# A change to a kernel

A Trainium2 kernel in raw Bass. Each change is traced through the code before it is run; then its result is given, and at the end why.

## The inputs

From the reference program:

~~~python
D_MODEL = 1024
BATCH = 1
SEQ = 256
DEPTH = 2
HEAD_DIM = 64
ROT_DIM = HEAD_DIM // 4
ROPE_THETA = 500000.0
EPS = 1e-6
Q_BLOCK = 128
A_HEADS = 4
IDX_HEADS = 8
IDX_DIM = 64
INDEX_TOPK = 256
B_HEADS = 4
MOBA_BLOCK = 256
MOBA_TOPK = 3
MOBA_Q_CHUNK = 16
C_HEADS = 4
C_VDIM = 2 * HEAD_DIM
D_FF = 2816
WIDTH_A = A_HEADS * HEAD_DIM
WIDTH_B = B_HEADS * HEAD_DIM
WIDTH_C = C_HEADS * C_VDIM
MIX_WIDTH = WIDTH_A + WIDTH_B + WIDTH_C
IN_SPLITS = (A_HEADS * HEAD_DIM, HEAD_DIM, HEAD_DIM, IDX_HEADS * IDX_DIM, IDX_DIM, IDX_HEADS,
             B_HEADS * HEAD_DIM, B_HEADS * HEAD_DIM, B_HEADS * HEAD_DIM,
             C_HEADS * 2 * HEAD_DIM, C_HEADS * 2 * HEAD_DIM, C_HEADS * C_VDIM,
             D_MODEL, D_MODEL, D_MODEL)
IN_WIDTH = sum(IN_SPLITS)
SSD_EXPAND = 2
SSD_D_INNER = SSD_EXPAND * D_MODEL
SSD_HEAD_DIM = 64
SSD_HEADS = SSD_D_INNER // SSD_HEAD_DIM
SSD_GROUPS = 4
SSD_HPG = SSD_HEADS // SSD_GROUPS
SSD_STATE = 128
SSD_CONV = 4
SSD_CHUNK = 128
def setup_inputs(seed=0):
    out = dict(first_inputs(seed))
    for name, value in second_inputs(seed + 1).items():
        if name != "x":
            out[name + "_2"] = value
    return out
def setup_inputs(seed=0):
    import zlib
    import numpy as np
    out = dict(_drawn_inputs(seed))
    spreads = {}
    factors = {'diff_subln_g': 3.215,
     'ln_ffn1_2': 5.673,
     'ln_mix_2': 3.231,
     'conv_b_2': 4.037,
     'ssd_norm_2': 19.364,
     'q_lora_norm_2': 8.0,
     'kv_lora_norm_2': 8.0,
     'q_norm_2': 8.0,
     'k_norm_2': 8.0,
     'ln_ffn2_2': 6.806,
     'd_skip_2': 8.0}
    for name, (base, spread) in spreads.items():
        noise = np.random.default_rng([zlib.crc32(name.encode()), seed]).standard_normal(out[name].shape)
        drawn = base * np.exp(spread * noise) if base else spread * noise
        out[name] = __import__('jax').numpy.asarray(drawn.astype(out[name].dtype))
    for name, factor in factors.items():
        out[name] = (out[name] * factor).astype(out[name].dtype)
    return out
~~~

## The kernel

This version passes the check below. Parts that the changes do not touch are left out, as marked.

~~~python
import math
import numpy as np
import concourse.bass as bass
from concourse import mybir
from contextlib import ExitStack
F32 = mybir.dt.float32
I32 = mybir.dt.int32
ALU = mybir.AluOpType
ACT = mybir.ActivationFunctionType
AX = mybir.AxisListType
P = 128
SEQ, D, DEPTH, FF = 256, 1024, 2, 2816
TT = SEQ // P
KD = D // P
KF = FF // P
# ... lines 16 to 18 left out
RAW, SPLIT, CHUNK = 3, 3, 2048
R32 = mybir.dt.float32r
HD = 64
# ... lines 22 to 36 left out
C_ID, C_TRI, C_MASK, C_KEEP, C_FREQ, C_END = 0, 128, 256, 384, 512, 552
# ... lines 38 to 51 left out
def build_program(nc, t, out):
    ctx = ExitStack()
    with ctx:
        def sb(name, shape, dt=F32):
            return ctx.enter_context(nc.sbuf_tensor(name, shape, dt))
        sems = []
        def sem(name):
            s = ctx.enter_context(nc.semaphore(name))
            sems.append(s)
            return s
        x = sb("x", [P, TT, D])
        h_hi = sb("h_hi", [P, KD, SEQ], R32)
        h_lo = sb("h_lo", [P, KD, SEQ], R32)
# ... lines 65 to 71 left out
        rows = sb("rows", [P, 2, P])
        cols = sb("cols", [P, 2, P])
        vecs = sb("vecs", [P, 800])
        junk = sb("junk", [P, D])
        stat = sb("stat", [P, 256])
# ... lines 77 to 80 left out
        psum = ctx.enter_context(nc.psum_tensor("banks", [P, 8, 512], F32))
# ... lines 82 to 84 left out
        ident, tri = const[:, C_ID:C_TRI], const[:, C_TRI:C_MASK]
# ... lines 86 to 89 left out
        landed = [sem(f"landed{i}") for i in range(RAW)]
        hi_made = sem("hi_made")
        lo_made = {"V": sem("lo_by_vector"), "G": sem("lo_by_gpsimd")}
        chunk_read = sem("chunk_read")
        filled = [sem(f"filled{i}") for i in range(8)]
        bank_read = [sem(f"bank_read{i}") for i in range(8)]
        params = sem("params")
        first_gains = sem("first_gains")
        v_step = sem("v_step")
        squares = sem("squares")
        rstd_made = sem("rstd_made")
        scores_made = sem("scores_made")
        probs_made = sem("probs_made")
        mixed_made = sem("mixed_made")
        io = sem("io")
        laid = sem("laid")
        rope_args = sem("rope_args")
        rope_sines = sem("rope_sines")
        gates_done = sem("gates_done")
        params2 = sem("params2")
        conv_sums = sem("conv_sums")
        convolved = sem("convolved")
        x_weighed = sem("x_weighed")
        segments = sem("segments")
        decays = sem("decays")
        maps_made = sem("maps_made")
# ... lines 116 to 121 stand in the diff
        assert numbers == list(range(numbers[0], numbers[0] + len(numbers)))
        def clear_all():
            nc.sync.sem_clear(range(numbers[0], numbers[-1] + 1))
            nc.all_engine_barrier()
        class Chain:
            def __init__(self, eng, s):
                self.eng, self.s, self.n = eng, s, 0
            def link(self, ins):
                self.n += 1
                ins.then_inc(self.s, 1)
                self.eng.wait_ge(self.s, self.n)
            def link_read(self, ins, read):
                ins.then_inc(read[0], 1)
                self.eng.wait_ge(*read)
        class Banks:
            def __init__(self, makers):
                self.n, self.at, self.next = [0] * 8, {}, {"g": 0, "a": 0}
                self.makers = makers
# ... lines 140 to 145 stand in the diff
                    bank = self.next[pool] + (0 if pool == "g" else 4)
                    self.next[pool] = (self.next[pool] + 1) % 4
                if self.n[bank]:
                    pe.wait_ge(bank_read[bank], self.n[bank])
                self.n[bank] += 1
                assert name not in self.at, name
                self.at[name] = bank, self.n[bank], len(self.through)
                return psum[:, bank, :], filled[bank]
            def was_read(self, eng, name):
                eng.wait_ge(bank_read[self.at[name][0]], self.at[name][1])
            def was_filled(self, eng, name):
                eng.wait_ge(filled[self.at[name][0]], self.at[name][1])
        def group(w, l, kt, c0, n):
            kc = CHUNK // n if kt * n > CHUNK else kt
            kc = {5: 4, 10: 8}.get(kc, kc)
            rows_ = w[l].rearrange("o (k p) n -> p (o k) n", p=P)
            return [(rows_[:, k:k + kc, c0:c0 + n], kc, n) for k in range(0, kt, kc)]
        def stream(sp, banks, chunks, vectors):
            for c, (src, kc, n) in enumerate(chunks):
                if 0 <= c - 5 < len(vectors):
                    to, small, done = vectors[c - 5]
                    sp.dma_start(to, small).then_inc(done, 16)
                if c >= RAW:
                    sp.wait_ge(*banks.lo[c - RAW])
                sp.dma_start(raw[:, c % RAW, 0:kc * n].rearrange("p (k n) -> p k n", n=n),
                             src).then_inc(landed[c % RAW], 16)
        def second_parts(eng, banks, chunks, c):
            _, kc, n = chunks[c]
            eng.wait_ge(hi_made, c + 1)
            eng.tensor_tensor(w_lo[:, c % SPLIT, 0:kc * n], raw[:, c % RAW, 0:kc * n],
                              w_hi[:, c % SPLIT, 0:kc * n].bitcast(F32), ALU.subtract).then_inc(banks.lo[c][0], 1)
# ... lines 177 to 180 left out
        class Split:
# ... lines 182 to 184 left out
            def upto(self, last):
                while self.c <= min(last, len(self.chunks) - 1):
                    c = self.c
                    _, kc, n = self.chunks[c]
                    if self.first:
                        self.eng.wait_ge(landed[c % RAW], 16 * (c // RAW + 1))
                        if c >= SPLIT:
                            self.eng.wait_ge(*self.banks.through[c - SPLIT])
                        self.eng.activation(w_hi[:, c % SPLIT, 0:kc * n], raw[:, c % RAW, 0:kc * n],
                                            ACT.Copy).then_inc(hi_made, 1)
# ... lines 195 to 197 left out
            def read(self, name):
                bank, n, c = self.banks.at[name]
                self.upto(c + self.ahead)
                self.eng.wait_ge(filled[bank], n)
                return psum[:, bank, :], (bank_read[bank], n)
# ... lines 203 to 207 left out
            def was_read(self, name):
                self.before(name)
                self.banks.was_read(self.eng, name)
        def take(pe, banks, chunks):
            c = banks.chunks
            banks.chunks += 1
            _, kc, n = chunks[c]
            pe.wait_ge(*banks.lo[c])
            view = lambda w: w[:, c % SPLIT, 0:kc * n].rearrange("p (k n) -> p k n", n=n)
            return view(w_hi), view(w_lo), kc, n
        def mul(pe, ps, lhs, rhs, first, last):
            (ah, al), (bh, bl) = lhs, rhs
            pe.matmul(ps, al, bh, start=first, stop=False)
            pe.matmul(ps, ah, bl, start=False, stop=False)
            return pe.matmul(ps, ah, bh, start=False, stop=last)
        def chunk_done(banks, mm, name):
            if name:
                bank, n, c = banks.at[name]
                mm.then_inc(filled[bank], 1)
                banks.through.append((filled[bank], n))
                banks.at[name] = bank, n, len(banks.through)
            else:
# ... lines 230 to 236 stand in the diff
                if k0 == 0:
                    ps = [banks.begin(pe, f"{name}.{i}")[0] for i in range(TT)]
                for i in range(TT):
                    for k in range(kc):
                        if ready and i == 0:
                            ready(k0 + k)
                        tok = slice(i * P, (i + 1) * P)
                        mm = mul(pe, ps[i][:, 0:n], (lhs[0][:, k0 + k, tok], lhs[1][:, k0 + k, tok]),
                                 (wh[:, k, :], wl[:, k, :]), k0 + k == 0, k0 + k == kt - 1)
                    if i < TT - 1 and k0 + kc == kt:
# ... lines 247 to 252 stand in the diff
                chunk_done(banks, mm, f"{name}.{TT - 1}" if k0 == kt else None)
                yield
# ... lines 255 to 281 stand in the diff
            for a, tile in enumerate(tiles):
                for i in range(TT):
                    n = tile(i).shape[1]
                    mm = pe.transpose(ps[0:n, a * SEQ + i * P:a * SEQ + (i + 1) * P], tile(i), ident)
            mm.then_inc(done, 1)
        def split_turned(sp_, v, name, hi, lo, k, gain=None):
            ps, read = sp_.read(name)
            dve = sp_.eng
            if gain is None:
                o = lambda d: d[:, k:k + 2, :].rearrange("p a b -> p (a b)")
                v.link(dve.tensor_copy(o(hi), ps))
                dve.tensor_tensor(o(lo), ps, o(hi).bitcast(F32), ALU.subtract).then_inc(read[0], 1)
            else:
                for a in range(2):
                    v.link(dve.tensor_scalar(hi[:, k + a, :], ps[:, a * SEQ:(a + 1) * SEQ], gain(k + a), None, ALU.mult))
                for a in range(2):
# ... lines 298 to 317 stand in the diff
            v.link(dve.tensor_scalar(hv, ss, scale, EPS, ALU.mult, ALU.add))
            v.link(dve.tensor_scalar(out_.bitcast(I32), hv.bitcast(I32), -0.5, 1597463007.0, ALU.mult, ALU.add))
            v.link(dve.tensor_scalar(hv, hv, -0.5, None, ALU.mult))
            for _ in range(3):
                v.link(dve.tensor_tensor(y2, out_, out_, ALU.mult))
                v.link(dve.tensor_tensor(y2, y2, hv, ALU.mult))
# ... lines 324 to 342 stand in the diff
                    banks.was_read(pe, f"hT{n}.{k // 2}")
            return ready
        FG = [(c0, min(512, FF - c0)) for c0 in range(0, FF, 512)]
        act_hi = place("act_hi", 0, KF, SEQ, dt=R32)
        act_lo = place("act_lo", KF * SEQ, KF, SEQ, dt=R32)
        sg = place("sg", 2 * KF * SEQ, 2, TT, 512)
        act_tok = place("act_tok", 2 * KF * SEQ + 2048, 2, TT, 512)
        def ffn_chunks(gate, up, down, l, first):
            (g, gc), (u, uc) = gate, up
            found = []
            for c0, n in FG:
                found += group(g, l, KD, gc + c0, n) + group(u, l, KD, uc + c0, n)
            if first:
# ... lines 356 to 363 stand in the diff
                    if q == 0:
                        for i in range(TT):
                            banks.was_read(pe, f"up{f}.{j}.{i}")
# ... lines 367 to 373 stand in the diff
            late = len(FG) - 1
            def ready(k):
                if k % 2 == 0 and k < 4 * late:
# ... lines 377 to 383 stand in the diff
        def ffn_act(spa, banks, f, n):
            act = spa.eng
            spa.before(f"hT{n}.3")
            act.wait_ge(rstd_made, n + 1)
            for j, (c0, width) in enumerate(FG):
                for i in range(TT):
                    ps, read = spa.read(f"gate{f}.{j}.{i}")
                    if j >= 2:
                        spa.was_read(f"up{f}.{j - 2}.{i}")
                    act.activation(sg[:, j % 2, i, 0:width], ps[:, 0:width], ACT.Silu,
                                   scale=rstd[:, i:i + 1]).then_inc(read[0], 1)
# ... lines 395 to 421 left out
        def scores_pe(pe, banks, s, step):
            for u, pairs in enumerate(step.maps):
                ps, done = banks.begin(pe, f"sc{s}.{u}", bank=4 + u)
                for m, (q, k) in enumerate(pairs):
                    mm = pe.matmul(ps[:, 0:step.keys], q[:, step.i * P:(step.i + 1) * P],
                                   k[:, 0:step.keys], start=m == 0, stop=m == len(pairs) - 1)
                mm.then_inc(done, 1)
        def turn_pe(pe, banks, s, step):
# ... lines 430 to 433 left out
            ps, done = banks.begin(pe, f"tp{s}", bank=6)
            for u in range(len(step.values)):
                for j in range(step.i + 1):
                    mm = pe.transpose(ps[:, u * SEQ + j * P:u * SEQ + (j + 1) * P],
                                      bufs.p[:, s % 2, u, j * P:(j + 1) * P], ident)
            mm.then_inc(done, 1)
        def values_pe(pe, banks, s, step):
            banks.was_read(pe, f"tp{s}")
            ps, done = banks.begin(pe, f"pv{s}", bank=7)
            for u, value in enumerate(step.values):
                for j in range(step.i + 1):
                    rhs = value(j)
                    n = rhs.shape[1]
                    mm = pe.matmul(ps[:, u * n:(u + 1) * n], bufs.pT[:, s % 2, u, j * P:(j + 1) * P], rhs,
                                   start=j == 0, stop=j == step.i)
            mm.then_inc(done, 1)
        def scores_dve(spv, v, banks, s, step):
            dve = spv.eng
            to = bufs.p[:, s % 2, :, 0:step.keys]
            for u in range(2):
# ... lines 454 to 456 left out
                dve.scalar_tensor_tensor(to[:, u, :], ps[:, 0:step.keys], step.scale, step.bias,
                                         ALU.mult, ALU.add).then_inc(read[0], 1)
            for u in range(2):
                banks.was_read(dve, f"sc{s}.{u}")
            dve.tensor_reduce(soft[:, s, 0:2], to, AX.X, ALU.max, negate=True).then_inc(scores_made, 1)
        def probs_act(spa, s, step):
# ... lines 463 to 465 left out
            for u in range(2):
                to = bufs.p[:, s % 2, u, 0:step.keys]
                ins = act.activation(to, to, ACT.Exp, bias=soft[:, s, u:u + 1], accum_out=soft[:, s, 2 + u:3 + u])
            ins.then_inc(probs_made, 1)
        def mixed_dve(spv, v, s, step):
# ... lines 471 to 473 left out
            if step.combined:
# ... lines 475 to 477 left out
                dve.scalar_tensor_tensor(a, b, soft[:, s, 6:7], a, ALU.mult, ALU.add).then_inc(mixed_made, 1)
        def turned_act(spa, banks, s, step):
# ... lines 480 to 483 left out
            spa.eng.activation(bufs.pT[:, s % 2, 0:n, 0:step.keys],
                               ps.rearrange("p (u k) -> p u k", u=2)[:, 0:n, 0:step.keys], ACT.Copy).then_inc(read[0], 1)
        def values_dve(spv, banks, s, step):
            ps, read = spv.read(f"pv{s}")
            for u, to in enumerate(step.to):
                n = to.shape[1]
                ins = spv.eng.tensor_scalar(to, ps[:, u * n:(u + 1) * n], soft[:, s, 4 + u:5 + u], None, ALU.mult)
            ins.then_inc(read[0], 1)
# ... lines 492 to 502 left out
        def rotate(v, x1, x2, to1, to2, nh, half, f0, tmp):
# ... lines 504 to 506 left out
            for n, (a, b) in enumerate(((x1, c), (x2, s), (x2, c), (x1, s))):
                ins = dve.tensor_tensor(tmp[n], a, b, ALU.mult)
                v.n += 1
                ins.then_inc(v_step, 1)
# ... lines 511 to 513 left out
        def copied(eng, to, ps, i, read):
            return eng.activation(to, ps, ACT.Copy, scale=rstd[:, i:i + 1]).then_inc(read[0], 1)
# ... lines 516 to 577 left out
        QK = ([columns(QA), columns(QA + P), lambda i: twice[:, 0, i, :], lambda i: twice[:, 1, i, :]]
              + [columns(QI + P * j) for j in range(4)] + [columns(QB + P * j) for j in range(4)]
              + [columns(QC + P * j) for j in range(8)])
# ... lines 581 to 589 stand in the diff
            for j in range(3):
                main(j)
            for j in range(4):
                turn_qk(j, 1)
            main(3)
            for j in range(4):
                banks.was_read(pe, f"tr{j}")
            for i in range(TT):
                for p in range(4):
                    for u in range(2):
                        ps, done = banks.begin(pe, f"ix{i}{p}{u}", bank=4 + 2 * (p % 2) + u)
                        pe.matmul(ps[:, 0:(i + 1) * P], qk(4 + p, HD * u)[:, i * P:(i + 1) * P],
                                  qk(3, HD * u)[:, 0:(i + 1) * P], start=True, stop=True).then_inc(done, 1)
# ... lines 603 to 630 left out
            def ready(first):
                def wait(k):
                    if k % 2 == 0:
                        banks.was_read(pe, f"oT{(first + k) // 2}")
                return wait
            o = lambda k: (o_hi[:, k:k + 4, :], o_lo[:, k:k + 4, :])
            finish(deep(pe, banks, chunks, "ya", o(0), 2, 0, ready(0)))
            finish(deep(pe, banks, chunks, "yb", o(2), 2, 4, ready(2)))
            pe.wait_ge(laid, 4)
            for j in (2, 3):
                turn_o(j, j - 2)
            finish(deep(pe, banks, chunks, "yc", o(4), 4, 0, ready(4)))
            pe.wait_ge(merged_made, 1)
# ... lines 644 to 650 stand in the diff
                c0, n = MG[j]
                for i in range(TT):
                    ps, read = spa.read(f"pj{j}.{i}")
                    copied(act, proj[:, i, c0:c0 + n], ps[:, 0:n], i, read)
            def turned(js):
                for j in js:
                    ps, read = spa.read(f"tr{j}")
                    act.activation(qkT[:, 2 * j:2 * j + 2, :].rearrange("p a b -> p (a b)"), ps, ACT.Copy).then_inc(read[0], 1)
            def gate(j):
# ... lines 660 to 666 left out
            act.activation(stat[:, 10:12], stat[:, 10:12], ACT.Exp).then_inc(act_vec, 1)
# ... lines 668 to 842 left out
        m2_hi = place("m2_hi", 14528, KD, SEQ, dt=R32)
        m2_lo = place("m2_lo", 16576, KD, SEQ, dt=R32)
# ... lines 845 to 857 left out
        XB = (4, 5, 0, 1, 2, 3)
# ... lines 859 to 881 left out
        def rows2(l):
            found = []
            for m, r0, name in ((0, 8, "ln_mix_2"), (0, 16, "ln_ffn2_2"), (0, 24, "conv_w_2"),
# ... lines 885 to 887 left out
                found.append((rows[r0:r0 + src.shape[0], m, :], src, params))
# ... lines 889 to 897 left out
                                      [o2[:, i, P * (2 * p + u):P * (2 * p + u + 1)] for u in range(2)],
                                      SQ2, causal(i)))
            return found
# ... lines 901 to 908 stand in the diff
                        for i in range(TT):
                            banks.was_read(pe, f"xb{p}.{i}")
                    turn(pe, banks, f"xbT{p}.{q}", [lambda i, k=k: xbc_tok[:, p % 2, i, k * P:(k + 1) * P]
                                                    for k in (2 * q, 2 * q + 1)])
            def turn_x(g):
                pe.wait_ge(convolved, g + 3)
                for j in range(TT):
                    ps, done = banks.begin(pe, f"xs{g}{j}", "a")
                    for k in range(4):
                        mm = pe.transpose(ps[:, k * P:(k + 1) * P], xbcT[:, 4 * g + k, j * P:(j + 1) * P], ident)
                    mm.then_inc(done, 1)
            for p in range(6):
# ... lines 921 to 923 left out
                if p == 2:
                    pe.wait_ge(laid, 1)
                    ps, done = banks.begin(pe, "acum", "a")
                    for j in range(TT):
                        pe.matmul(ps[:, 32 * j:32 * j + 32], tri, dta[:, j, :], start=True, stop=True)
                    pe.matmul(ps[:, 64:96], ones[:, :], dta[:, 0, :], start=True, stop=True).then_inc(done, 1)
                if p == 4:
                    pe.wait_ge(convolved, 2)
                    for j in range(TT):
                        ps, done = banks.begin(pe, f"cb{j}", "a")
                        for g in range(GROUPS):
                            tok = slice(j * P, (j + 1) * P)
                            mm = pe.matmul(ps[:, g * P:(g + 1) * P], xbcT[:, 16 + g, tok], xbcT[:, 20 + g, tok],
                                           start=True, stop=True)
                        mm.then_inc(done, 1)
                    ps, done = banks.begin(pe, "Bt", "a")
                    for g in range(GROUPS):
                        mm = pe.transpose(ps[:, g * P:(g + 1) * P], xbcT[:, 16 + g, 0:P], ident)
                    mm.then_inc(done, 1)
# ... lines 943 to 947 left out
            def state_of(g):
# ... lines 949 to 951 left out
                ps, done = banks.begin(pe, f"st{g}", "a")
                pe.matmul(ps, B_tok[:, g * P:(g + 1) * P], x_state[:, g % 2, :], start=True, stop=True).then_inc(done, 1)
            def off_of(g):
                banks.was_read(pe, f"st{g}")
                ps, done = banks.begin(pe, f"of{g}", "a")
                pe.matmul(ps, xbcT[:, 20 + g, P:SEQ], state[:, g % 2, :], start=True, stop=True).then_inc(done, 1)
# ... lines 958 to 976 left out
            for s in range(n + 2):
                if s < n:
                    g, j, hh = SCAN[s]
                    ps, done = banks.begin(pe, f"R{s}", bank=4 + s % 2)
                    for q in range(4):
                        head = 8 * g + 4 * hh + q
                        mm = pe.matmul(ps[:, q * P:(q + 1) * P], dta[:, j, head:head + 1].broadcast_to([P, P]), tri,
                                       start=True, stop=True)
                    mm.then_inc(done, 1)
# ... lines 986 to 990 left out
                if s >= 2:
                    g, j, hh = SCAN[s - 2]
                    pe.wait_ge(maps_made, s - 1)
                    ps, done = banks.begin(pe, f"dg{s - 2}", bank=6 + s % 2)
                    for q in range(4):
                        c0 = HD * (8 * g + 4 * hh + q)
                        mm = pe.matmul(ps[:, q * HD:(q + 1) * HD], maps_of(s - 2)[:, q, :], xdt[:, j, c0:c0 + HD],
                                       start=True, stop=True)
                    mm.then_inc(done, 1)
# ... lines 1000 to 1010 left out
            finish(deep(pe, banks, chunks, "so", (y_hi, y_lo), KI2,
                        ready=lambda k: banks.was_read(pe, f"yT{k // 2}")))
# ... lines 1013 to 1024 left out
            for s in range(STEPS2 + 2):
                if s < STEPS2:
                    scores_pe(pe, banks, s, steps[s])
                    if s % 2 == 0:
                        next(gate_steps[s // 2])
                    else:
                        finish(gate_steps[s // 2])
# ... lines 1032 to 1035 left out
            for s in (STEPS2 - 2, STEPS2 - 1):
                banks.was_read(pe, f"pv{s}")
            for j in range(4):
                turn(pe, banks, f"oT{j}", [lambda i, k=k: o2[:, i, k * P:(k + 1) * P] for k in (2 * j, 2 * j + 1)])
            finish(deep(pe, banks, chunks, "ym", (o2_hi, o2_lo), KD, ready=lambda k: banks.was_read(pe, f"oT{k // 2}")))
# ... lines 1041 to 1047 stand in the diff
                spa.before(f"xbT{j}.1")
                act.wait_ge(conv_sums, j + 1)
                to = xbcT[:, 4 * XB[j]:4 * XB[j] + 4, :].rearrange("p a b -> p (a b)")
                act.activation(to, to, ACT.Silu).then_inc(convolved, 1)
# ... lines 1052 to 1056 left out
            narrow("m0", 0, 512)
            act.wait_ge(vec_act, 1)
            act.activation(decay[:, 0, 0, 0:64], decay[:, 0, 0, 0:64], ACT.Exp, scale=-1.0)
            act.activation(ALOG, ALOG, ACT.Exp).then_inc(act_vec, 1)
            for p in range(6):
# ... lines 1062 to 1071 left out
                if p == 4:
                    ps, read = spa.read("Bt")
                    act.activation(B_tok[:, :], ps, ACT.Copy).then_inc(read[0], 1)
# ... lines 1075 to 1077 left out
            for g in range(GROUPS):
# ... lines 1079 to 1081 left out
                act.activation(state[:, g % 2, :], ps, ACT.Copy).then_inc(read[0], 1)
# ... lines 1083 to 1093 left out
            for j in range(3):
# ... lines 1095 to 1097 left out
                act.activation(q2[:, 0, 512 * j:512 * j + 512], ps, ACT.Copy, scale=rstd_q[:, 0:1]).then_inc(read[0], 1)
            spa.before("uq2.1")
            act.wait_ge(gated, 4)
            for i in range(TT):
                for half in range(2):
                    act.wait_ge(squares, 4 + 2 * i + half)
                    act.activation(junk[:, :], y[:, i, D * half:D * half + D], ACT.Square,
                                   accum_out=stat[:, 144 + 2 * i + half:145 + 2 * i + half]).then_inc(squares, 1)
            for j in range(4):
                ps, read = spa.read(f"kv{j}.0")
                act.activation(kv2[:, 0, 512 * j:512 * j + 512], ps, ACT.Copy, scale=rstd_kv[:, 0:1]).then_inc(read[0], 1)
            for m, to in enumerate((qT2, kT2)):
                for p in range(6):
                    ps, read = spa.read(f"qk{m}{p}")
                    act.activation(to[:, 2 * p:2 * p + 2, :].rearrange("p a b -> p (a b)"), ps, ACT.Copy).then_inc(read[0], 1)
# ... lines 1113 to 1128 left out
        def z_silu(spa, banks, z):
            for i in range(TT):
# ... lines 1131 to 1133 left out
                spa.eng.activation(xdt[:, i, 512 * z:512 * z + 512], ps, ACT.Silu, scale=rstd[:, i:i + 1]).then_inc(read[0], 1)
        def mix2_dve(spv, v, banks):
# ... lines 1136 to 1272 left out
            dve.wait_ge(squares, 8)
# ... lines 1274 to 1343 left out
        with nc.Block() as block:
# ... lines 1345 to 1352 left out
            def _(act):
                act.wait_ge(rope_args, 1)
                act.activation(rope[:, 1, :, :].rearrange("p a b -> p (a b)"), ang, ACT.Sin).then_inc(rope_sines, 1)
                act.activation(sn, ang, ACT.Sin, scale=0.5).then_inc(rope_sines, 1)
            @block.vector
            def _(dve):
# ... lines 1359 to 1369 left out
                v.link(dve.tensor_scalar(turns, ang, 1.0 / (2 * math.pi), 12582912.0, ALU.mult, ALU.add))
                v.link(dve.tensor_scalar(turns, turns, 12582912.0, None, ALU.subtract))
# ... lines 1372 to 1374 left out
                for c in (c1, c2, c3):
                    v.link(dve.scalar_tensor_tensor(ang, turns, -c, ang, ALU.mult, ALU.add))
                dve.tensor_scalar(ang, ang, 3.1415925, -3.1415925, ALU.min, ALU.max).then_inc(rope_args, 1)
                dve.wait_ge(rope_sines, 2)
                v.link(dve.tensor_tensor(sn, sn, sn, ALU.mult))
                v.link(dve.tensor_scalar(rope[:, 0, :, :].rearrange("p a b -> p (a b)"), sn, -2.0, 1.0, ALU.mult, ALU.add))
        clear_all()
        def gain(n):
            return lambda k: cols[:, 0, n * KD + k:n * KD + k + 1]
        def ffn_makers(chunks):
            return ["GV"[c > 1 and c % 2 == 0] for c in range(len(chunks))]
        def mixer_makers(chunks):
            return ["G"] * len(chunks)
        with nc.Fori(0, DEPTH) as layer:
            l = bass.ds(layer, 1)
            ffn_w = [[(t["ffn_w_gate"][:, f], 0), (t["ffn_w_up"][:, f], 0), t["ffn_w_down"][:, f]] for f in range(2)]
            ffns, mixer = [ffn_chunks(*w, l, f == 0) for f, w in enumerate(ffn_w)], mix1_chunks(l)
            chunks = ffns[0] + mixer + ffns[1]
            banks = Banks(ffn_makers(ffns[0]) + mixer_makers(mixer) + ffn_makers(ffns[1]))
            with nc.Block() as block:
                @block.tensor
                def _(pe):
                    norm_pe(pe, banks, 0)
# ... lines 1398 to 1408 stand in the diff
                    sp.dma_start(rows[0:24, 0, :],
                                 t["norm_g"][l].rearrange("o n (k p) -> (o n k) p", p=P)).then_inc(first_gains, 16)
# ... lines 1411 to 1413 left out
                    gpsimd_parts(pool, banks, chunks)
                @block.scalar
# ... lines 1416 to 1426 stand in the diff
                def _(dve):
                    v = Chain(dve, v_step)
                    spv = Split(dve, banks, chunks, False)
                    ps, read = spv.read("gains")
                    v.link_read(dve.tensor_copy(cols[:, 0, 0:24], ps[:, 0:24]), read)
                    norm_dve(spv, v, banks, 0, gain(0))
                    ffn_dve(spv, v, banks, 0)
                    norm_dve(spv, v, banks, 1, gain(1), "down0", 0.5)
# ... lines 1435 to 1441 stand in the diff
        with nc.Fori(0, DEPTH) as layer:
            l = bass.ds(layer, 1)
            ffn1_w = ((t["ffn1_w13_2"], 0), (t["ffn1_w13_2"], FF), t["ffn1_w2_2"])
            ffn2_w = ((t["ffn2_w13_2"], 0), (t["ffn2_w13_2"], FF), t["ffn2_w2_2"])
            ffns, mixer = [ffn_chunks(*w, l, f == 0) for f, w in enumerate((ffn1_w, ffn2_w))], mix2_chunks(l)
            chunks = ffns[0] + mixer + ffns[1]
            banks = Banks(ffn_makers(ffns[0]) + mixer_makers(mixer) + ffn_makers(ffns[1]))
            with nc.Block() as block:
                @block.tensor
                def _(pe):
                    norm_pe(pe, banks, 0)
# ... lines 1453 to 1467 stand in the diff
                    sp.dma_start(rows[0:KD, 0, :],
                                 t["ln_ffn1_2"][l].rearrange("o (k p) -> (o k) p", p=P)).then_inc(first_gains, 16)
# ... lines 1470 to 1472 left out
                    gpsimd_parts(pool, banks, chunks)
                @block.scalar
# ... lines 1475 to 1485 stand in the diff
                def _(dve):
                    v = Chain(dve, v_step)
                    spv = Split(dve, banks, chunks, False)
                    ps, read = spv.read("gains")
                    v.link_read(dve.tensor_copy(cols[:, 0, 0:KD], ps[:, 0:KD]), read)
                    norm_dve(spv, v, banks, 0, gain(0))
                    ffn_dve(spv, v, banks, 0)
                    for m, n in enumerate((120, 46)):
                        ps, read = spv.read(f"gains{m}")
                        v.link_read(dve.tensor_copy(cols[:, m, 0:n], ps[:, 0:n]), read)
                    norm_dve(spv, v, banks, 1, gain(1), "down0", 0.5)
# ... lines 1497 to 1503 stand in the diff
            @block.sync
            def _(sp):
# ... lines 1506 to 1521 left out
~~~

## The check

Each version is built for the chip and then run in the instruction-level simulator with its race detector on. The run must end, and the outputs must be finite and agree with the reference within bounds. A version can fail by a data race, a semaphore race, a deadlock, NaN or inf, wrong values, a read of memory that it has not written, or a refusal by the build. The simulator fills memory that was never written with NaN and refuses most reads of bytes that still belong to an earlier tile. The race detector takes semaphore waits and drains, with what follows from them, as order. Queue order serves between TensorE's matmuls and transposes, except in the row-tile case below; on another engine it does not order a compute instruction's write after an earlier compute instruction's read, whatever the distance. It also counts as data races, when nothing orders them, two engines on one PSUM bank and 32-partition quadrant, reads included; two matmuls from different row tiles of one tiling mode into one bank and quadrant; and two Pool instructions in which different Q7 cores both read or both write the same 16 partitions, the cores being counted from each operand's start partition. A wait on an engine's compute instruction covers its earlier compute instructions. Most reads of SBUF or PSUM bytes last written under another tensor's name are refused, padding included.

## Change 1, to the kernel above

~~~diff
--- before.py
+++ after.py
@@ -116,6 +116,7 @@
         gated = sem("gated")
         top_used = sem("top_used")
         merged_made = sem("merged_made")
+        turned_high = sem("turned_high")
         act_vec = sem("act_vec")
         vec_act = sem("vec_act")
         numbers = [s.num for s in sems]
@@ -140,6 +141,7 @@
                 self.lo = [(lo_made[m], makers[:c + 1].count(m)) for c, m in enumerate(makers)]
                 self.chunks = 0
                 self.partly = 0
+                self.highs, self.high_at = 0, {}
                 self.through = []
             def begin(self, pe, name, pool="g", bank=None):
                 if bank is None:
@@ -230,7 +232,7 @@
                 mm.then_inc(chunk_read, 1)
                 banks.partly += 1
                 banks.through.append((chunk_read, banks.partly))
-        def product(pe, banks, chunks, name, lhs, kt, ready=None, halves=False):
+        def product(pe, banks, chunks, name, lhs, kt, ready=None, halves=False, between=None):
             k0 = 0
             while k0 < kt:
                 wh, wl, kc, n = take(pe, banks, chunks)
@@ -247,6 +249,8 @@
                         bank = banks.at[f"{name}.{i}"]
                         banks.at[f"{name}.{i}"] = bank[0], bank[1], len(banks.through)
                         mm.then_inc(filled[bank[0]], 1)
+                    if between and k0 == i == 0:
+                        between()
                     if halves and i < TT - 1:
                         yield
                 k0 += kc
@@ -255,27 +259,39 @@
         def finish(steps):
             for _ in steps:
                 pass
-        def deep(pe, banks, chunks, name, lhs, kt, bank0=0, ready=None):
+        def deep(pe, banks, chunks, name, lhs, kt, bank0=0, ready=None, between=None):
+            def part(chunk, k0, half):
+                wh, wl = chunk
+                for i in range(TT):
+                    for k in range(2):
+                        if ready and half == 0 and i == 0:
+                            ready(k0 + k)
+                        tok, to = slice(i * P, (i + 1) * P), slice(half * 512, half * 512 + 512)
+                        mm = mul(pe, psum[:, bank0 + 2 * half + i, :],
+                                 (lhs[0][:, k0 + k, tok], lhs[1][:, k0 + k, tok]),
+                                 (wh[:, k, to], wl[:, k, to]), k0 + k == 0, k0 + k == kt - 1)
+                    if k0 + 2 == kt and (half, i) != (1, TT - 1):
+                        at = banks.at[f"{name}.{i}{half}"]
+                        banks.at[f"{name}.{i}{half}"] = at[0], at[1], len(banks.through)
+                        mm.then_inc(filled[at[0]], 1)
+                return mm
             for k0 in range(0, kt, 2):
-                wh, wl, kc, n = take(pe, banks, chunks)
+                if k0 + 2 == kt and between:
+                    break
+                chunk = take(pe, banks, chunks)[0:2]
                 if k0 == 0:
-                    for i in range(TT):
-                        for half in range(2):
-                            banks.begin(pe, f"{name}.{i}{half}", bank=bank0 + 2 * i + half)
-                for half in range(2):
-                    for i in range(TT):
-                        for k in range(2):
-                            if ready and half == 0 and i == 0:
-                                ready(k0 + k)
-                            tok, to = slice(i * P, (i + 1) * P), slice(half * 512, half * 512 + 512)
-                            mm = mul(pe, psum[:, bank0 + 2 * i + half, :],
-                                     (lhs[0][:, k0 + k, tok], lhs[1][:, k0 + k, tok]),
-                                     (wh[:, k, to], wl[:, k, to]), k0 + k == 0, k0 + k == kt - 1)
-                        if k0 + 2 == kt and (half, i) != (1, TT - 1):
-                            at = banks.at[f"{name}.{i}{half}"]
-                            banks.at[f"{name}.{i}{half}"] = at[0], at[1], len(banks.through)
-                            mm.then_inc(filled[at[0]], 1)
-                chunk_done(banks, mm, f"{name}.{TT - 1}1" if k0 + 2 == kt else None)
+                    for half in range(2):
+                        for i in range(TT):
+                            banks.begin(pe, f"{name}.{i}{half}", bank=bank0 + 2 * half + i)
+                part(chunk, k0, 0)
+                if k0 + 4 == kt and between:
+                    late = take(pe, banks, chunks)[0:2]
+                    part(late, k0 + 2, 0)
+                    chunk_done(banks, part(chunk, k0, 1), None)
+                    between()
+                    chunk_done(banks, part(late, k0 + 2, 1), f"{name}.{TT - 1}1")
+                else:
+                    chunk_done(banks, part(chunk, k0, 1), f"{name}.{TT - 1}1" if k0 + 2 == kt else None)
                 yield
         def turn(pe, banks, name, tiles, pool="a", bank=None):
             ps, done = banks.begin(pe, name, pool, bank)
@@ -298,20 +314,38 @@
                     ins = dve.scalar_tensor_tensor(lo[:, k + a, :], ps[:, a * SEQ:(a + 1) * SEQ], gain(k + a),
                                                    hi[:, k + a, :].bitcast(F32), ALU.mult, ALU.subtract)
                 ins.then_inc(read[0], 1)
-        def norm_pe(pe, banks, n, update=None):
-            for j in range(4):
+        def norm_pe(pe, banks, n, update=None, js=range(4)):
+            for j in js:
                 if update and j % 2 == 0:
                     for i in range(TT):
                         banks.was_read(pe, f"{update}.{i}{j // 2}")
                 turn(pe, banks, f"hT{n}.{j}", [lambda i, k=k: x[:, i, k * P:(k + 1) * P] for k in (2 * j, 2 * j + 1)])
-        def norm_act(spa, banks, n, update=None, more=0):
+        def high_turned(spa, name, hi, k, gain):
+            ps, read = spa.read(name)
+            for a in range(2):
+                ins = spa.eng.activation(hi[:, k + a, :], ps[:, a * SEQ:(a + 1) * SEQ], ACT.Copy, scale=gain(k + a))
+            ins.then_inc(turned_high, 1)
+            spa.banks.highs += 1
+            spa.banks.high_at[name] = spa.banks.highs
+        def low_turned(spv, name, hi, lo, k, gain):
+            ps, read = spv.read(name)
+            spv.eng.wait_ge(turned_high, spv.banks.high_at[name])
+            for a in range(2):
+                ins = spv.eng.scalar_tensor_tensor(lo[:, k + a, :], ps[:, a * SEQ:(a + 1) * SEQ], gain(k + a),
+                                                   hi[:, k + a, :].bitcast(F32), ALU.mult, ALU.subtract)
+            ins.then_inc(read[0], 1)
+        def norm_act(spa, banks, n, gain, update=None, more=0):
+            def square(i):
+                if i or n:
+                    spa.eng.wait_ge(squares, 2 * n + more + i)
+                spa.eng.activation(junk[:, :], x[:, i, :], ACT.Square, accum_out=stat[:, i:i + 1]).then_inc(squares, 1)
+            for j in range(4):
+                high_turned(spa, f"hT{n}.{j}", h_hi, 2 * j, gain)
             for i in range(TT):
                 if update:
                     for half in range(2):
                         spa.was_read(f"{update}.{i}{half}")
-                if i or n:
-                    spa.eng.wait_ge(squares, 2 * n + more + i)
-                spa.eng.activation(junk[:, :], x[:, i, :], ACT.Square, accum_out=stat[:, i:i + 1]).then_inc(squares, 1)
+                square(i)
         def rsqrt(v, ss, scale, out_, work):
             dve = v.eng
             y2, hv = work
@@ -324,19 +358,19 @@
                 v.link(dve.scalar_tensor_tensor(out_, y2, 1.5, out_, ALU.add, ALU.mult))
         rstd = stat[:, 2:4]
         def norm_dve(spv, v, banks, n, gain, update=None, factor=1.0, more=0):
-            if update:
-                residual(spv, update, factor)
-            for j in range(4):
-                split_turned(spv, v, f"hT{n}.{j}", h_hi, h_lo, 2 * j, gain)
+            for half in range(2):
+                if update:
+                    residual(spv, update, factor, half)
+                for j in (2 * half, 2 * half + 1):
+                    low_turned(spv, f"hT{n}.{j}", h_hi, h_lo, 2 * j, gain)
             spv.eng.wait_ge(squares, 2 * (n + 1) + more)
             rsqrt(v, stat[:, 0:2], 1.0 / D, rstd, (stat[:, 4:6], stat[:, 6:8]))
             spv.eng.sem_inc(rstd_made, 1)
-        def residual(spv, name, factor):
-            for half in range(2):
-                for i in range(TT):
-                    ps, read = spv.read(f"{name}.{i}{half}")
-                    to = x[:, i, half * 512:half * 512 + 512]
-                    spv.eng.scalar_tensor_tensor(to, ps, factor, to, ALU.mult, ALU.add).then_inc(read[0], 1)
+        def residual(spv, name, factor, half):
+            for i in range(TT):
+                ps, read = spv.read(f"{name}.{i}{half}")
+                to = x[:, i, half * 512:half * 512 + 512]
+                spv.eng.scalar_tensor_tensor(to, ps, factor, to, ALU.mult, ALU.add).then_inc(read[0], 1)
         def h_ready(pe, banks, n):
             def ready(k):
                 if k % 2 == 0:
@@ -356,8 +390,9 @@
                 (src, kc, n), half = found[0], found[0][1] // 2
                 found[0:1] = [(src[:, 0:half, :], half, n), (src[:, half:kc, :], kc - half, n)]
             return found + group(down, l, KF, 0, D)
-        def ffn_pe(pe, banks, chunks, f, n):
+        def ffn_pe(pe, banks, chunks, f, n, update=None, after=None):
             h = (h_hi, h_lo)
+            banks.next["g"] = 0
             def turn_acts(j):
                 c0, width = FG[j]
                 for q in range(width // 256):
@@ -367,7 +402,8 @@
                     turn(pe, banks, f"actT{f}.{j}.{q}",
                          [lambda i, k=k: act_tok[:, j % 2, i, k * P:(k + 1) * P] for k in (2 * q, 2 * q + 1)])
             for j in range(len(FG)):
-                finish(product(pe, banks, chunks, f"gate{f}.{j}", h, KD, h_ready(pe, banks, n) if j == 0 else None))
+                finish(product(pe, banks, chunks, f"gate{f}.{j}", h, KD, h_ready(pe, banks, n) if j == 0 else None,
+                               between=(lambda: norm_pe(pe, banks, n, update, (2, 3))) if update and j == 0 else None))
                 finish(product(pe, banks, chunks, f"up{f}.{j}", h, KD))
                 if j:
                     turn_acts(j - 1)
@@ -377,7 +413,7 @@
                     banks.was_read(pe, f"actT{f}.{k // 4}.{k % 4 // 2}")
                 elif k % 2 == 0:
                     banks.was_read(pe, f"actT{f}.{late}.0")
-            down = deep(pe, banks, chunks, f"down{f}", (act_hi, act_lo), KF, ready=ready)
+            down = deep(pe, banks, chunks, f"down{f}", (act_hi, act_lo), KF, ready=ready, between=after)
             next(down)
             turn_acts(late)
             finish(down)
@@ -581,9 +617,11 @@
         STEPS1 = 16
         def mix1_pe(pe, banks, chunks):
             h = (h_hi, h_lo)
+            banks.next["g"] = 0
             gate_steps = [product(pe, banks, chunks, f"gg{j}", h, KD, halves=j >= 2) for j in range(6)]
             def main(j):
-                finish(product(pe, banks, chunks, f"pj{j}", h, KD, h_ready(pe, banks, 1) if j == 0 else None))
+                finish(product(pe, banks, chunks, f"pj{j}", h, KD, h_ready(pe, banks, 1) if j == 0 else None,
+                               between=(lambda: norm_pe(pe, banks, 1, "down0", (2, 3))) if j == 0 else None))
             def turn_qk(j, n):
                 pe.wait_ge(laid, n)
                 turn(pe, banks, f"tr{j}", QK[2 * j:2 * j + 2])
@@ -644,7 +682,8 @@
             for j in range(4):
                 turn(pe, banks, f"mT{j}", [lambda i, k=k: merged[:, i, k * P:(k + 1) * P] for k in (2 * j, 2 * j + 1)])
             finish(deep(pe, banks, chunks, "wo", (m_hi, m_lo), KD,
-                        ready=lambda k: banks.was_read(pe, f"mT{k // 2}")))
+                        ready=lambda k: banks.was_read(pe, f"mT{k // 2}"),
+                        between=lambda: norm_pe(pe, banks, 2, "wo", (0, 1))))
         def mix1_act(spa, banks):
             act = spa.eng
             def main(j):
@@ -901,8 +940,10 @@
         SCAN = [(g, j, hh) for g in range(GROUPS) for j in range(TT) for hh in range(2)]
         def mix2_pe(pe, banks, chunks):
             h = (h_hi, h_lo)
+            banks.next["g"] = 0
             ready = h_ready(pe, banks, 1)
-            finish(product(pe, banks, chunks, "m0", h, KD, ready))
+            finish(product(pe, banks, chunks, "m0", h, KD, ready,
+                           between=lambda: norm_pe(pe, banks, 1, "down0", (2, 3))))
             def turn_xbc(p):
                 for q in range(2):
                     if q == 0:
@@ -1041,7 +1082,8 @@
             pe.wait_ge(merged_made, 1)
             for j in range(4):
                 turn(pe, banks, f"mT{j}", [lambda i, k=k: ys[:, i, k * P:(k + 1) * P] for k in (2 * j, 2 * j + 1)])
-            finish(deep(pe, banks, chunks, "wo", (m2_hi, m2_lo), KD, ready=lambda k: banks.was_read(pe, f"mT{k // 2}")))
+            finish(deep(pe, banks, chunks, "wo", (m2_hi, m2_lo), KD, ready=lambda k: banks.was_read(pe, f"mT{k // 2}"),
+                        between=lambda: norm_pe(pe, banks, 2, "wo", (0, 1))))
         def mix2_act(spa, banks):
             act = spa.eng
             def silu(j):
@@ -1398,11 +1440,9 @@
                     pe.wait_ge(first_gains, 16)
                     ps, done = banks.begin(pe, "gains", "g")
                     pe.transpose(ps[:, 0:24], rows[0:24, 0, :], ident[0:24, 0:24]).then_inc(done, 1)
-                    ffn_pe(pe, banks, chunks, 0, 0)
-                    norm_pe(pe, banks, 1, "down0")
+                    ffn_pe(pe, banks, chunks, 0, 0, after=lambda: norm_pe(pe, banks, 1, "down0", (0, 1)))
                     mix1_pe(pe, banks, chunks)
-                    norm_pe(pe, banks, 2, "wo")
-                    ffn_pe(pe, banks, chunks, 1, 2)
+                    ffn_pe(pe, banks, chunks, 1, 2, "wo")
                     assert banks.chunks == len(chunks)
                 @block.sync
                 def _(sp):
@@ -1416,11 +1456,12 @@
                 def _(act):
                     spa = Split(act, banks, chunks, True)
                     spa.upto(1)
-                    norm_act(spa, banks, 0)
+                    spa.was_read("gains")
+                    norm_act(spa, banks, 0, gain(0))
                     ffn_act(spa, banks, 0, 0)
-                    norm_act(spa, banks, 1, "down0")
+                    norm_act(spa, banks, 1, gain(1), "down0")
                     mix1_act(spa, banks)
-                    norm_act(spa, banks, 2, "wo")
+                    norm_act(spa, banks, 2, gain(2), "wo")
                     ffn_act(spa, banks, 1, 2)
                     spa.upto(len(chunks))
                 @block.vector
@@ -1435,7 +1476,8 @@
                     mix1_dve(spv, v, banks)
                     norm_dve(spv, v, banks, 2, gain(2), "wo", 1.0)
                     ffn_dve(spv, v, banks, 1)
-                    residual(spv, "down1", 0.5)
+                    for half in range(2):
+                        residual(spv, "down1", 0.5, half)
                     spv.upto(len(chunks))
             clear_all()
         bufs.p, bufs.pT = probs2, probsT2
@@ -1453,15 +1495,15 @@
                     pe.wait_ge(first_gains, 16)
                     ps, done = banks.begin(pe, "gains", "g")
                     pe.transpose(ps[:, 0:KD], rows[0:KD, 0, :], ident[0:KD, 0:KD]).then_inc(done, 1)
-                    ffn_pe(pe, banks, chunks, 0, 0)
-                    pe.wait_ge(params, 16 * 7)
-                    for m, n in enumerate((120, 46)):
-                        ps, done = banks.begin(pe, f"gains{m}", bank=4 + m)
-                        pe.transpose(ps[:, 0:n], rows[0:n, m, :], ident[0:n, 0:n]).then_inc(done, 1)
-                    norm_pe(pe, banks, 1, "down0")
+                    def early():
+                        pe.wait_ge(params, 16 * 7)
+                        for m, n in enumerate((120, 46)):
+                            ps, done = banks.begin(pe, f"gains{m}", bank=4 + m)
+                            pe.transpose(ps[:, 0:n], rows[0:n, m, :], ident[0:n, 0:n]).then_inc(done, 1)
+                        norm_pe(pe, banks, 1, "down0", (0, 1))
+                    ffn_pe(pe, banks, chunks, 0, 0, after=early)
                     mix2_pe(pe, banks, chunks)
-                    norm_pe(pe, banks, 2, "wo")
-                    ffn_pe(pe, banks, chunks, 1, 2)
+                    ffn_pe(pe, banks, chunks, 1, 2, "wo")
                     assert banks.chunks == len(chunks)
                 @block.sync
                 def _(sp):
@@ -1475,11 +1517,13 @@
                 def _(act):
                     spa = Split(act, banks, chunks, True)
                     spa.upto(1)
-                    norm_act(spa, banks, 0)
+                    spa.was_read("gains")
+                    norm_act(spa, banks, 0, gain(0))
                     ffn_act(spa, banks, 0, 0)
-                    norm_act(spa, banks, 1, "down0")
+                    spa.was_read("gains0")
+                    norm_act(spa, banks, 1, gain(1), "down0")
                     mix2_act(spa, banks)
-                    norm_act(spa, banks, 2, "wo", 4)
+                    norm_act(spa, banks, 2, gain(2), "wo", 4)
                     ffn_act(spa, banks, 1, 2)
                     spa.upto(len(chunks))
                 @block.vector
@@ -1497,7 +1541,8 @@
                     mix2_dve(spv, v, banks)
                     norm_dve(spv, v, banks, 2, gain(2), "wo", 1.0, 4)
                     ffn_dve(spv, v, banks, 1)
-                    residual(spv, "down1", 0.5)
+                    for half in range(2):
+                        residual(spv, "down1", 0.5, half)
                     spv.upto(len(chunks))
             clear_all()
         with nc.Block() as block:
~~~

### Trace

1. The hunks in order:
- New semaphore `turned_high`, and counters `highs`/`high_at` on `Banks`.
- `product` gains `between`, called when `k0 == i == 0`.
- `deep` moves outputs to banks `bank0 + 2 * half + i`. With `between` it takes its last two chunks together.
- `norm_pe` takes `js`. `high_turned` (ScalarE) writes `h_hi`, `low_turned` (VectorE) writes `h_lo`, and both read one hT bank.
- `norm_act` does the high parts and then the squares. `norm_dve` and `residual` go by halves.
- `ffn_pe`, `mix1_pe` and `mix2_pe` set `banks.next["g"] = 0` and pass `between`/`after`.
- The loop bodies move `norm_pe` inside, `early()` moves the second loop's gains, and ScalarE gets `was_read("gains")` and `was_read("gains0")`.

2. `turned_high`: is it cleared and counted correctly? It is created before `numbers`, so `clear_all` covers it. Three norms of four give 1..12 per layer. `high_at` is filled while the scalar body is traced and read in the vector body, which comes later in the block. `Banks` is new per loop. No other engine increments it, so value n means exactly the n-th pair.

3. `deep` for `down0`: kt=22, k0=0,2,...,16 ordinary. At k0=18, call the chunk C:
- `part(chunk, 18, 0)`, take C+1, `part(late, 20, 0)` fills `down0.00` (bank 0) and `down0.10` (bank 1).
- `part(chunk, 18, 1)` increments `chunk_read`, so `through[C]` is set.
- `between()`, then `part(late, 20, 1)` fills `down0.01` (bank 2), and `chunk_done` fills `down0.11` (bank 3).
At k0=20 the loop breaks. Every bank gets k=0..21 once, start at 0 and stop at 21. For `wo`, kt=8, the pair is k0=4 and 6. `ya` (kt=2) and `yc` (kt=4) have no `between` and take the else branch. Begin and matmul use the same bank formula.

4. Do two held chunks starve the ring? SPLIT is 3. The high part of C+1 waits for `through[C-2]`, already complete; raw slot reuse needs `lo[C-2]`. The take of C+1 needs nothing from C. The recorded index for `down0.00` is now C although it uses C+1: would VectorE wait on it without making a V-owned low part of C+1? `read` calls `upto(c + self.ahead)`. The value of `ahead` is in left-out lines. For an ahead of 1 to 3, C+1 is made before any wait on `through[C]`. For `wo` the makers are all "G", so VectorE owns nothing there. For `down0`, an ahead of at least 1 is needed; the printed call adds it, though its number is not printed.

5. `between` in `deep`: `norm_pe(..., (0, 1))` waits for `down0.00` and `down0.10` reads. VectorE does `residual(..., 0)` first, needing only those two fills. hT1.0 and hT1.1 read x columns 0..511, exactly half 0. They go to pool "a" (banks 4..7), disjoint from 0..3. Their index is C+1. With ahead 2, ScalarE then makes up to C+3, waiting for `through[C]`, which was incremented before `between`. No cycle.

6. `between` in `product`: does the first chunk ask for hT.2 before it is transposed? For n=512, `CHUNK // n` = 4, so k=0..3 and `ready` waits for hT.0 and hT.1 only. Then hT.2 and hT.3 are issued, and k=4 waits for hT.2. This holds for gate (the split first chunk belongs only to f=0, which has no `between`) and for `m0`. For `pj0` the width `MG[0]` is left out; 384 gives 5, mapped to 4, and 512 gives 4.
The outputs take banks 0 and 1 after the reset, whose owners `.00` and `.10` are read in half 0. Without the reset, banks 2 or 3 might be asked for. They too are released without ScalarE squares.

7. Half 1: PE waits for reads of `.01` and `.11`. VectorE reaches them after `low_turned` for hT.0 and hT.1, which wait for ScalarE. ScalarE needs only `filled` of those banks. It then goes to hT.2, calling `upto` first, so V chunks of the second FFN still get their high parts. After the four high parts it waits in `was_read(update...)` before the squares. No engine waits backwards.

8. PSUM and `h_hi` ordering. ScalarE reads the hT bank, its second activation does `then_inc(turned_high, 1)`, and VectorE does `wait_ge(turned_high, ...)` before reading. That wait covers both activations, so there is no bank collision. Only VectorE's last instruction increments `bank_read`, so the bank count remains one per use, and PE's reuse follows ScalarE transitively. PE's matmuls on `h_hi` wait for the same increment.
The write to `h_hi` follows old PE reads, because `filled` of hT covers earlier matmuls; the Trainium skill's TensorE page says matmuls complete in program order. It follows VectorE's old reads through the same chain, since PE's products waited on them. Whether `m_hi` shares bytes with `h_hi` is in left-out lines; `m2_hi` is placed apart.

9. Operands: ScalarE `Copy` with a `[P,1]` SBUF scale already occurs in `copied`, and a float32r output from Copy occurs for `w_hi`. It reads PSUM and writes SBUF, both legal by the Trainium skill's PSUM page. VectorE's low instruction has one PSUM input and one SBUF input.
High is the rounded product and low is product minus high, the same split as before.

10. `cols` on ScalarE: who writes it first? VectorE's `link_read` copy increments the gains bank; ScalarE waits by `was_read`. In loop two, `gain(1)` and `gain(2)` lie in `cols[:, 0, ...]`, covered by `gains0`. The overwrite of `cols` by `gains0` comes after VectorE has waited for turned_high 4, so ScalarE's norm 0 reads are over.

11. Does `was_read("gains")` deadlock? VectorE's read of gains has index 0 and makes V chunk 2 if ahead reaches it, needing `hi_made` 3; ScalarE did only `upto(1)`. `was_read` calls `self.before(name)`, whose body is left out. The old `ffn_act` called `before("hT0.3")`, also index 0, and then waited for `rstd_made`, reachable only after VectorE passed gains. So `before` at index 0 makes enough. That closes it.

12. `early()`: gains0 in bank 4 and gains1 in bank 5, then hT1.0/hT1.1 from pool "a". If they meet bank 4 or 5, `begin` waits for the gains read, which VectorE does before the residual. VectorE's gains reads need no `down0` read. The order matches. The `params` waits concern DMAs issued beside earlier chunks.

13. x and squares: ScalarE squares row i after both `was_read(update.i half)`, and the counts `2 * n + more + i` are unchanged (n=2, more=4 gives 8, after squares 4..7 of the mixer). VectorE's new writes to x follow the previous norm's squares, which it awaited, and PE's transposes, whose fills it awaited. `rstd` is written after ScalarE's squares, hence after its earlier reads.

14. Weighing: no fault appears in the printed lines. The riskiest access is ScalarE reading an hT bank and writing `h_hi` alongside VectorE, closed by `spv.eng.wait_ge(turned_high, spv.banks.high_at[name])`. What remains open lies in left-out lines: `ahead`, `MG[0]` and the place of `m_hi`. The forecast is a pass.

Verdict before the run: it passes the check (chance of passing: 83 in 100).

### Result

The version passed the check.

## Why change 1 passed

A near version deadlocked:

~~~text
DeadlockException: Deadlock detected!
simulate(): machine quiescent with 22 timeline(s) still parked — deadlock:
  core 0 I-10684: parked on SemWait { wait: SyncWait { sync_type: semaphore, id: 103, ant_name: Some("hi_made"), wait_mode: sem_ge_imm, wait_value: Some(26), wait_reg: None }, receive_overhead_ns: 35 }
  core 0 I-10962: parked on SemWait { wait: SyncWait { sync_type: semaphore, id: 119, ant_name: Some("bank_read4"), wait_mode: sem_ge_imm, wait_value: Some(5), wait_reg: None }, receive_overhead_ns: 4 }
[cut]
~~~

From that version to this one:

~~~diff
--- before.py
+++ after.py
@@ -1422,6 +1422,4 @@
                 v.link(dve.tensor_scalar(rope[:, 0, :, :].rearrange("p a b -> p (a b)"), sn, -2.0, 1.0, ALU.mult, ALU.add))
         clear_all()
-        def gains_made(act, banks, name):
-            banks.was_read(act, name)
         def gain(n):
             return lambda k: cols[:, 0, n * KD + k:n * KD + k + 1]
@@ -1459,5 +1457,5 @@
                     spa = Split(act, banks, chunks, True)
                     spa.upto(1)
-                    gains_made(act, banks, "gains")
+                    spa.was_read("gains")
                     norm_act(spa, banks, 0, gain(0))
                     ffn_act(spa, banks, 0, 0)
@@ -1520,8 +1518,8 @@
                     spa = Split(act, banks, chunks, True)
                     spa.upto(1)
-                    gains_made(act, banks, "gains")
+                    spa.was_read("gains")
                     norm_act(spa, banks, 0, gain(0))
                     ffn_act(spa, banks, 0, 0)
-                    gains_made(act, banks, "gains0")
+                    spa.was_read("gains0")
                     norm_act(spa, banks, 1, gain(1), "down0")
                     mix2_act(spa, banks)
~~~

The easiest place to break was ScalarE's new wait for the `gains0` copy. ScalarE alone makes the high weight parts (`.then_inc(hi_made, 1)`), so it may park only after making those PE needs to reach what it waits for. `spa.was_read("gains0")` ensures this: `self.before(name)` stands ahead of `self.banks.was_read(self.eng, name)`. The body of `before` is left out.

The near version's `gains_made` called `banks.was_read(act, name)` alone. In the second loop, pool "a" gives bank 4 to `hT0.0` and then three times to the eleven `actT0` turns. `gains0` in `bank=4` is its fifth use, which matches `bank_read4` at 5, likely ScalarE's wait.

`hi_made` at 26 is the high part of chunk 25. The first FFN has 23 gate/up chunks and 11 down chunks, so chunk 25 is the down product's third. Its high part would come from parked ScalarE. `early()` transposes `gains0` only after the down product has taken its later chunks, so PE never got there.

The rule is a circular wait. It comes from the code and the message.

On a chip. No chip run of this version is shown, and a pass in the simulator leaves that open.

The trace in hindsight. Step 11 reached the deciding mechanism, `before` ahead of the bank wait, but only for `gains`. It rested on that left-out body and inferred its effect from the old `before("hT0.3")`.

Step 12 took `gains0` and checked only VectorE's order ("The order matches"). It left untested ScalarE's duty to make the high parts of the down chunks, which is the near version's deadlock.

Step 4 is false in "For `down0`, an ahead of at least 1 is needed". There are 34 chunks, so C is 32 and C+1 is 33. `c % 2 == 0` gives 33 to "G", so VectorE owns no low part there.

Steps 4, 6 and 8 left `ahead`, `MG[0]` and the place of `m_hi` open. The pass shows no fault from them under the checker.

To carry over. When a new wait is put on an engine that also produces pipelined weight parts, check that it first makes every part the awaited instruction depends on. Do this for each new wait separately, counting chunks up to the place where the awaited instruction is issued.
